# A change to a kernel

A Trainium2 kernel in Tile. Each change is traced through the code before it is run; then its result is given, and at the end why.

## The inputs

From the reference program:

~~~python
D_MODEL = 1024
BATCH = 1
SEQ = 512
DEPTH = 2
BLOCK = 128
HEAD_DIM = 64
N_HEADS_FOX = 16
N_HEADS_DIL = 16
WIDTH_FOX = N_HEADS_FOX * HEAD_DIM
WIDTH_DIL = N_HEADS_DIL * HEAD_DIM
DIL_PATTERNS = ((128, 1), (512, 4), (2048, 16))
N_HEADS_RET = 4
RET_QK_DIM = 256
RET_V_DIM = 512
RET_CHUNK = 128
ROT_BASE = 10000.0
EPS = 1e-6
NEG = -1e30
N_EVEN = (DEPTH + 1) // 2
N_ODD = DEPTH // 2
EVEN_IN = 4 * WIDTH_FOX + N_HEADS_FOX + 4 * WIDTH_DIL
EVEN_MIX = WIDTH_FOX + WIDTH_DIL
ODD_IN = 2 * N_HEADS_RET * RET_QK_DIM + 2 * N_HEADS_RET * RET_V_DIM
ODD_MIX = N_HEADS_RET * RET_V_DIM
kernel_name = "hybrid_fox_dilated_retention_trunk"
f32 = jnp.float32
_drawn_inputs = setup_inputs
def setup_inputs(seed: int = 0) -> dict:
    key = jax.random.key(seed)
    ks = jax.random.split(key, 12)
    x = jax.random.normal(ks[0], (BATCH, SEQ, D_MODEL), f32)
    even_norm = 1.0 + 0.02 * jax.random.normal(ks[1], (N_EVEN, D_MODEL), f32)
    even_w_in = jax.random.normal(ks[2], (N_EVEN, D_MODEL, EVEN_IN), f32) * D_MODEL ** -0.5
    even_b_f = jax.random.uniform(ks[3], (N_EVEN, N_HEADS_FOX), f32, 1.0, 5.0)
    even_w_out = jax.random.normal(ks[4], (N_EVEN, EVEN_MIX, D_MODEL), f32) * EVEN_MIX ** -0.5
    odd_norm = 1.0 + 0.02 * jax.random.normal(ks[5], (N_ODD, D_MODEL), f32)
    odd_w_in = jax.random.normal(ks[6], (N_ODD, D_MODEL, ODD_IN), f32) * D_MODEL ** -0.5
    odd_w_out = jax.random.normal(ks[7], (N_ODD, ODD_MIX, D_MODEL), f32) * ODD_MIX ** -0.5
    final_norm = 1.0 + 0.02 * jax.random.normal(ks[8], (D_MODEL,), f32)
    return {"x": x, "even_norm": even_norm, "even_w_in": even_w_in, "even_b_f": even_b_f,
            "even_w_out": even_w_out, "odd_norm": odd_norm, "odd_w_in": odd_w_in,
            "odd_w_out": odd_w_out, "final_norm": final_norm}
def setup_inputs(seed=0):
    import zlib
    import numpy as np
    out = dict(_drawn_inputs(seed))
    spreads = {}
    factors = {'even_norm': 6.559,
     'final_norm': 8.992,
     'odd_norm': 8.0,
     'odd_w_in': 2.768,
     'odd_w_out': 2.772}
    for name, (base, spread) in spreads.items():
        noise = np.random.default_rng([zlib.crc32(name.encode()), seed]).standard_normal(out[name].shape)
        drawn = base * np.exp(spread * noise) if base else spread * noise
        out[name] = __import__('jax').numpy.asarray(drawn.astype(out[name].dtype))
    for name, factor in factors.items():
        out[name] = (out[name] * factor).astype(out[name].dtype)
    return out
~~~

## The kernel

This version passes the check below. Lines that stand in the diff are not repeated here, as marked.

~~~python
from contextlib import ExitStack
import numpy as np
import concourse.bass as bass
from concourse import mybir
from concourse._compat import with_exitstack
F32 = mybir.dt.float32
F32R = mybir.dt.float32r
AF = mybir.ActivationFunctionType
ALU = mybir.AluOpType
PSUM = bass.MemoryType.PSUM
P = 128
S = 512
D = 1024
KT = D // P
NT = S // P
EPS = 1e-6
MASKED = 1e30
OFF = (0, 128, 384, 768)
OFFT = (0, 512, 896, 1152)
TRI = 1280
def _tables():
    p = np.arange(P)[:, None]
    g = np.arange(S)[None, :]
    ident = np.eye(P, dtype=np.float32)
    d = p - g + 384
    mult = ((d >= 0) & (d <= 128)).astype(np.int64)
    mult += (d >= 0) & (d % 4 == 0)
    mult += (d >= 0) & (d % 16 == 0)
    dil = np.where(mult > 0, -np.log(np.maximum(mult, 1).astype(np.float64)), MASKED).astype(np.float32)
    causal = np.where(np.arange(P)[None, :] <= p, 0.0, MASKED).astype(np.float32)
    half = 128
    inv = (np.float32(1.0) / (np.float32(10000.0) ** np.linspace(0.0, 1.0, half, dtype=np.float32))).astype(np.float32)
    ang = (np.arange(S, dtype=np.float32)[None, :] * inv[:, None]).astype(np.float32)
    rot = np.stack([np.cos(ang.astype(np.float64)), np.sin(ang.astype(np.float64))], axis=1).astype(np.float32)
    lg = np.log1p(-np.power(np.float32(2.0), np.float32(-5.0) - np.arange(4, dtype=np.float32))).astype(np.float32)
    rel = (g - p).astype(np.float64)
    dec = np.where(rel[:, None, :] >= 0,
                   np.exp(lg.astype(np.float64)[None, :, None] * np.maximum(rel, 0.0)[:, None, :]),
                   0.0) / 16.0
    return {"ident": ident, "dil": dil, "causal": causal, "rot": rot, "dec": dec.astype(np.float32)}
@with_exitstack
def trunk(ctx: ExitStack, tc, x, even_norm, even_w_in, even_b_f, even_w_out,
          odd_norm, odd_w_in, odd_w_out, final_norm, ident_d, dil_d, causal_d, rot_d, dec_d, out):
    nc = tc.nc
    pe, act, dve, pool = nc.tensor, nc.scalar, nc.vector, nc.gpsimd
    dma = nc.sync.dma_start
    keep = ctx.enter_context(tc.tile_pool(name="keep", bufs=1))
    wp = ctx.enter_context(tc.tile_pool(name="wp", bufs=3))
    sm = ctx.enter_context(tc.tile_pool(name="sm", bufs=4))
    pp = ctx.enter_context(tc.tile_pool(name="pp", bufs=3, space=PSUM))
    ps_s = ctx.enter_context(tc.tile_pool(name="ps_s", bufs=2, space=PSUM))
    ps_t = ctx.enter_context(tc.tile_pool(name="ps_t", bufs=2, space=PSUM))
    ps_o = ctx.enter_context(tc.tile_pool(name="ps_o", bufs=1, space=PSUM))
    def r32(ap):
        return ap.bitcast(F32)
    xres = keep.tile([P, NT, D], F32, name="xres")
    xT = keep.tile([P, 2, KT, S], F32R, name="xT")
    xsrc = x[0].rearrange("(t p) d -> p t d", p=P)
    for t in range(NT):
# ... lines 60 to 79 stand in the diff
            dve.tensor_tensor(lo, src, r32(hi), ALU.subtract)
# ... lines 81 to 87 stand in the diff
            for k in range(4):
                kt = 4 * q + k
# ... lines 90 to 148 stand in the diff
    with ExitStack() as l0:
        cst = l0.enter_context(tc.tile_pool(name="cst0", bufs=1))
        qp = l0.enter_context(tc.tile_pool(name="qp", bufs=5))
        gp = l0.enter_context(tc.tile_pool(name="gp", bufs=2))
        ap_ = l0.enter_context(tc.tile_pool(name="ap", bufs=4))
        dil = cst.tile([P, S], F32, name="dil")
        dma(out=dil, in_=dil_d)
        causal = cst.tile([P, P], F32, name="causal")
        dma(out=causal, in_=causal_d)
        bf = cst.tile([16, 1], F32, name="bf")
        dma(out=bf, in_=even_b_f.rearrange("o h -> h o"))
        c_th = cst.tile([P, NT, 16], F32, name="c_th")
# ... lines 161 to 167 stand in the diff
            l = cst.tile([P, KT, 16], F32R, name="fwl")
            split(h, l, raw)
            pf = pp.tile([P, S], F32, tag="p", name="pfa")
            for kt in range(KT):
                three(pf[0:16, :], h[:, kt, :], l[:, kt, :], xT[:, 0, kt, :], xT[:, 1, kt, :], kt == 0, kt == KT - 1)
            z = ap_.tile([16, S], F32, tag="y", name="fz", bufs=1)
            act.activation(z, pf[0:16, :], AF.Identity, bias=bf, scale=1.0)
            zt = ps_t.tile([P, NT, 16], F32, tag="t", name="ps_zt")
            for t in range(NT):
                pe.transpose(zt[:, t, :], z[:, t * P:(t + 1) * P], ident[0:16, 0:16])
            def tl(n):
                return cst.tile([P, NT * 16], F32, tag=n, name=n)
            zz = tl("f_z")
            dve.tensor_copy(zz, zt.rearrange("p t h -> p (t h)"))
            nz = tl("f_nz")
            dve.tensor_scalar(nz, zz, -1.0, None, ALU.mult)
            na = tl("f_na")
            dve.tensor_tensor(na, zz, nz, ALU.min)
            e = tl("f_e")
            act.activation(e, na, AF.Exp)
            den = tl("f_den")
            dve.tensor_scalar(den, e, 2.0, None, ALU.add)
            rec = tl("f_rec")
            dve.reciprocal(rec, den)
            s = tl("f_s")
            dve.tensor_tensor(s, e, rec, ALU.mult)
            s2 = tl("f_s2")
            dve.tensor_tensor(s2, s, s, ALU.mult)
            pol = tl("f_pol")
            dve.tensor_scalar(pol, s2, 1.0 / 21.0, None, ALU.mult)
            for n in (19, 17, 15, 13, 11, 9, 7, 5, 3):
                dve.scalar_tensor_tensor(pol, pol, 1.0 / n, s2, ALU.add, ALU.mult)
            dve.scalar_tensor_tensor(pol, pol, 1.0, s, ALU.add, ALU.mult)
            mz = tl("f_mz")
            dve.tensor_scalar(mz, zz, 0.0, None, ALU.min)
            lf = tl("f_lf")
            dve.scalar_tensor_tensor(lf, pol, -2.0, mz, ALU.mult, ALU.add)
            lt = ps_t.tile([16, S], F32, tag="t", name="ps_lt")
            for t in range(NT):
# ... lines 207 to 213 stand in the diff
            for t in range(NT):
# ... lines 215 to 223 stand in the diff
                dma(out=r32(qb[64:128, :, :]), in_=r32(qa[64:128, :, :]))
                dma(out=r32(qb[0:64, 0, :]), in_=r32(qa[64:128, 1, :]))
# ... lines 226 to 333 stand in the diff
        ap1 = l1.enter_context(tc.tile_pool(name="ap1", bufs=2))
        rot = cst.tile([P, 2, S], F32, name="rot")
        dma(out=rot, in_=rot_d)
# ... lines 337 to 411 stand in the diff
    import numpy as _np
    import concourse.bacc as _bacc
    import concourse.tile as _tile
    from concourse import mybir as _mybir
    from concourse.bass_utils import run_bass_kernel_spmd as _run
    nc = _bacc.Bacc("TRN2", target_bir_lowering=False, num_devices=1)
    arrays, args = {}, []
    named = [(name, _np.ascontiguousarray(inputs[name])) for name in _INS] + list(_tables().items())
    for name, a in named:
        arrays[f"in_{name}_dram"] = a
        args.append(nc.dram_tensor(f"in_{name}_dram", a.shape, _mybir.dt.from_np(a.dtype), kind="ExternalInput").ap())
    for i, (shape, dtype) in enumerate(_OUTS):
        dt = _mybir.dt.from_np(_np.dtype(dtype))
        args.append(nc.dram_tensor(f"out_{i}_dram", shape, dt, kind="ExternalOutput").ap())
    with _tile.TileContext(nc) as tc:
        trunk(tc, *args)
    r = _run(nc, [arrays], core_ids=[0])
    got = tuple(r.results[0][f"out_{i}_dram"] for i in range(len(_OUTS)))
    return got[0]
~~~

## The check

Each version is built for the chip and then run in the instruction-level simulator with its race detector on. The run must end, and the outputs must be finite and agree with the reference within bounds. A version can fail by a data race, a semaphore race, a deadlock, NaN or inf, wrong values, a read of memory that it has not written, or a refusal by the build. The simulator fills memory that was never written with NaN and refuses most reads of bytes that still belong to an earlier tile. Tile gives a tile its slot at its first write; tiles of one tag take their slots in the order in which the code first writes them, while other ready work may be reordered; a deadlock over slots is found when the kernel is built.

## Change 1, to the kernel above

~~~diff
--- before.py
+++ after.py
@@ -60,20 +60,26 @@
         dma(out=xres[:, t, :], in_=xsrc[:, t, :])
     ident = keep.tile([P, P], F32, name="ident")
     dma(out=ident, in_=ident_d)
-    eps = keep.tile([P, 1], F32, name="eps")
-    pool.memset(eps, EPS)
     def norm_gain(g_row):
         g = keep.tile([P, D], F32, tag="gain", name="gain")
         dma(out=g, in_=g_row.partition_broadcast(P))
         return g
+    def rstd_of(v):
+        sd = sm.tile([P, 1], F32, tag="sd", name="sd")
+        act.activation(sd, v, AF.Sqrt)
+        r = sm.tile([P, 1], F32, tag="rs", name="rs")
+        dve.reciprocal(r, sd)
+        e = sm.tile([P, 1], F32, tag="re", name="re")
+        dve.scalar_tensor_tensor(e, r, v, r, ALU.mult, ALU.mult)
+        dve.tensor_scalar(e, e, -0.5, 1.5, ALU.mult, ALU.add)
+        dve.tensor_tensor(r, r, e, ALU.mult)
+        return r
     def rms(t, gain, dst):
         ss = sm.tile([P, 1], F32, tag="ss", name="ss")
         act.activation(dst, xres[:, t, :], AF.Square, accum_out=ss)
-        sd = sm.tile([P, 1], F32, tag="sd", name="sd")
-        act.activation(sd, ss, AF.Sqrt, bias=eps, scale=1.0 / D)
-        rs = sm.tile([P, 1], F32, tag="rs", name="rs")
-        dve.reciprocal(rs, sd)
-        dve.scalar_tensor_tensor(dst, xres[:, t, :], rs, gain, ALU.mult, ALU.mult)
+        v = sm.tile([P, 1], F32, tag="var", name="var")
+        dve.tensor_scalar(v, ss, 1.0 / D, EPS, ALU.mult, ALU.add)
+        dve.scalar_tensor_tensor(dst, xres[:, t, :], rstd_of(v), gain, ALU.mult, ALU.mult)
     def split(hi, lo, src, scale=1.0):
         act.activation(hi, src, AF.Copy, scale=scale)
         if scale == 1.0:
@@ -81,7 +87,7 @@
         else:
             dve.scalar_tensor_tensor(lo, src, scale, r32(hi), ALU.mult, ALU.subtract)
     def norm_transpose(t, gain):
-        xn = sm.tile([P, D], F32, tag="xn", name="xn", bufs=2)
+        xn = wp.tile([P, D], F32, tag="raw", name="xn")
         rms(t, gain, xn)
         for q in range(2):
             ps = ps_t.tile([P, 4, P], F32, tag="t", name="ps_xt")
@@ -90,59 +96,125 @@
                 pe.transpose(ps[:, k, :], xn[:, kt * P:(kt + 1) * P], ident)
             dst = xT[:, :, 4 * q:4 * q + 4, t * P:(t + 1) * P]
             split(dst[:, 0], dst[:, 1], ps)
-    def weights(src, deinterleave=False):
-        kt, n = src.shape[0] // P, src.shape[1]
-        raw = wp.tile([P, kt, n], F32, tag="raw", name="w_raw")
-        dma(out=raw, in_=src.rearrange("(k p) c -> p k c", p=P))
-        h = wp.tile([P, kt, n], F32R, tag="wh", name="w_h")
-        l = wp.tile([P, kt, n], F32R, tag="wl", name="w_l")
-        if deinterleave:
-            r = raw.rearrange("p k (f two) -> p k two f", two=2)
-            h4 = h.rearrange("p k (two f) -> p k two f", two=2)
-            l4 = l.rearrange("p k (two f) -> p k two f", two=2)
-            for e in range(2):
-                split(h4[:, :, e], l4[:, :, e], r[:, :, e])
-        else:
-            split(h, l, raw)
-        return h, l
+    plan, loaded, ready = [], [], []
+    def load_next():
+        if plan:
+            src, de = plan.pop(0)
+            raw = wp.tile([P, src.shape[0] // P, src.shape[1]], F32, tag="raw", name="w_raw")
+            dma(out=raw, in_=src.rearrange("(k p) c -> p k c", p=P))
+            loaded.append((raw, de))
+    def split_next():
+        if loaded:
+            raw, de = loaded.pop(0)
+            shape = list(raw.shape)
+            h = wp.tile(shape, F32R, tag="wh", name="w_h")
+            l = wp.tile(shape, F32R, tag="wl", name="w_l")
+            if de:
+                r = raw.rearrange("p k (f two) -> p k two f", two=2)
+                h4 = h.rearrange("p k (two f) -> p k two f", two=2)
+                l4 = l.rearrange("p k (two f) -> p k two f", two=2)
+                for e in range(2):
+                    split(h4[:, :, e], l4[:, :, e], r[:, :, e])
+            else:
+                split(h, l, raw)
+            ready.append((h, l))
+        load_next()
+    def weights():
+        split_next()
+        return ready.pop(0)
+    MM = 0.216
     def three(ps, ah, al, bh, bl, first, last):
         pe.matmul(ps, lhsT=ah, rhs=bh, start=first, stop=False)
         pe.matmul(ps, lhsT=ah, rhs=bl, start=False, stop=False)
         pe.matmul(ps, lhsT=al, rhs=bh, start=False, stop=last)
-    def proj_features(w, c0, deinterleave=False):
-        ps = [pp.tile([P, S], F32, tag="p", name=f"pf{b}") for b in range(2)]
-        for kc in range(2):
-            h, l = weights(w[kc * 512:(kc + 1) * 512, c0:c0 + 256], deinterleave)
-            for b in range(2):
-                for k in range(4):
-                    kt = kc * 4 + k
-                    cs = slice(b * P, (b + 1) * P)
-                    three(ps[b], h[:, k, cs], l[:, k, cs], xT[:, 0, kt, :], xT[:, 1, kt, :],
-                          kt == 0, kt == KT - 1)
-        return ps
-    def proj_tokens(w, c0):
-        ps = [pp.tile([P, 2, 256], F32, tag="p", name=f"pt{b}") for b in range(2)]
-        for kc in range(2):
-            h, l = weights(w[kc * 512:(kc + 1) * 512, c0:c0 + 256])
-            for t in range(NT):
-                for k in range(4):
-                    kt = kc * 4 + k
-                    ts_ = slice(t * P, (t + 1) * P)
-                    three(ps[t // 2][:, t % 2, :], xT[:, 0, kt, ts_], xT[:, 1, kt, ts_], h[:, k, :], l[:, k, :],
-                          kt == 0 and t % 2 == 0, kt == KT - 1 and t % 2 == 1)
-        return ps
-    def out_proj(yh, yl, w, r0, nk):
-        for cq in range(2):
-            ws = [weights(w[r0 + 256 * i:r0 + 256 * (i + 1), cq * 512:(cq + 1) * 512]) for i in range(nk // 2)]
-            for t in range(NT):
-                ps = pp.tile([P, 512], F32, tag="p", name="po")
-                for k in range(nk):
-                    h, l = ws[k // 2]
-                    ts_ = slice(t * P, (t + 1) * P)
-                    three(ps, yh[:, k, ts_], yl[:, k, ts_], h[:, k % 2, :], l[:, k % 2, :], k == 0, k == nk - 1)
-                xr = xres[:, t, cq * 512:(cq + 1) * 512]
-                dve.tensor_tensor(xr, ps, xr, ALU.add)
-    win = even_w_in[0]
+    def proj_features(w, c0, done, deinterleave=False):
+        chunks = [(w[kc * 512:(kc + 1) * 512, c0:c0 + 256], deinterleave) for kc in range(2)]
+        def work():
+            ps = [pp.tile([P, S], F32, tag="p", name=f"pf{b}") for b in range(2)]
+            for kc in range(2):
+                h, l = weights()
+                for b in range(2):
+                    for k in range(4):
+                        kt = kc * 4 + k
+                        cs = slice(b * P, (b + 1) * P)
+                        three(ps[b], h[:, k, cs], l[:, k, cs], xT[:, 0, kt, :], xT[:, 1, kt, :],
+                              kt == 0, kt == KT - 1)
+                        if kt == KT - 1:
+                            done(b, ps[b])
+                        yield 3 * MM
+        return chunks, work(), 48 * MM
+    def proj_tokens(w, c0, done):
+        chunks = [(w[kc * 512:(kc + 1) * 512, c0:c0 + 256], False) for kc in range(2)]
+        def work():
+            ps = [pp.tile([P, 2, 256], F32, tag="p", name=f"pt{b}") for b in range(2)]
+            for kc in range(2):
+                h, l = weights()
+                for t in range(NT):
+                    for k in range(4):
+                        kt = kc * 4 + k
+                        ts_ = slice(t * P, (t + 1) * P)
+                        three(ps[t // 2][:, t % 2, :], xT[:, 0, kt, ts_], xT[:, 1, kt, ts_], h[:, k, :], l[:, k, :],
+                              kt == 0 and t % 2 == 0, kt == KT - 1 and t % 2 == 1)
+                        if kt == KT - 1 and t % 2 == 1:
+                            done(t // 2, ps[t // 2])
+                        yield 1.5 * MM
+        return chunks, work(), 48 * MM
+    def out_proj(y, w, r0, nk, by_tile=None):
+        nc_ = nk // 2
+        chunks = [(w[r0 + 256 * i:r0 + 256 * (i + 1), cq * 512:(cq + 1) * 512], False)
+                  for cq in range(2) for i in range(nc_)]
+        def one(t, cq, ws):
+            yh, yl = y()
+            ps = pp.tile([P, 512], F32, tag="p", name="po")
+            for k in range(nk):
+                h, l = ws[k // 2]
+                ts_ = slice(t * P, (t + 1) * P)
+                three(ps, yh[:, k, ts_], yl[:, k, ts_], h[:, k % 2, :], l[:, k % 2, :], k == 0, k == nk - 1)
+                if k == nk - 1:
+                    xr = xres[:, t, cq * 512:(cq + 1) * 512]
+                    dve.tensor_tensor(xr, ps, xr, ALU.add)
+                yield 3 * MM
+        def work():
+            if by_tile is None:
+                for cq in range(2):
+                    ws = [weights() for _ in range(nc_)]
+                    for t in range(NT):
+                        yield from one(t, cq, ws)
+            else:
+                ws = [[weights() for _ in range(nc_)] for cq in range(2)]
+                for t in range(NT):
+                    for cq in range(2):
+                        yield from one(t, cq, ws[cq])
+                    by_tile(t)
+        return chunks, work(), 24 * nk * MM
+    def interleave(steps, fillers):
+        total = sum(f[2] for f in fillers)
+        spent, n = 0.0, len(steps)
+        flow = (c for f in fillers for c in f[1])
+        for i, step in enumerate(steps):
+            step()
+            while spent < total * (i + 1) / n - 0.3:
+                c = next(flow, None)
+                if c is None:
+                    break
+                spent += c
+        for _ in flow:
+            pass
+    win, win1 = even_w_in[0], odd_w_in[0]
+    late, R = {}, []
+    for hd in range(4):
+        r = dict(hd=hd)
+        qk = [proj_features(win1, c0 + 256 * hd, lambda b, ps, r=r, n=n: late["rotate"](r, n)(b, ps), True)
+              for n, c0 in (("k", 1024), ("q", 0))]
+        v, g = ([proj_tokens(win1, c0 + 512 * hd + 256 * c, lambda b, ps, r=r, n=n, c=c: late[n](r, c)(b, ps))
+                 for c in range(2)] for n, c0 in (("v", 2048), ("g", 4096)))
+        r["proj"] = v + g + qk if hd == 0 else qk + g + v
+        r["out"] = out_proj(lambda r=r: r["y"], odd_w_out[0], 512 * hd, 4,
+                            by_tile=(lambda t: late["final"](t)) if hd == 3 else None)
+        R.append(r)
+    fillers1 = R[0]["proj"] + [f for n in range(4) for f in (([R[n - 1]["out"]] if n else [])
+                                                             + (R[n + 1]["proj"] if n < 3 else []))] + [R[3]["out"]]
+    plan1 = [c for f in fillers1 for c in f[0]]
     gain0 = norm_gain(even_norm[0])
     for t in range(NT):
         norm_transpose(t, gain0)
@@ -161,7 +233,7 @@
         c_dram = l0.enter_context(tc.tile_pool(name="cdram", bufs=1, space=bass.MemoryType.DRAM)).tile(
             [16, S], F32, name="c_dram")
         def forget_gates():
-            c_hs = ap_.tile([16, S], F32, tag="bias", name="c_hs", bufs=1)
+            c_hs = ap_.tile([16, S], F32, tag="bias", name="c_hs", bufs=3)
             raw = cst.tile([P, KT, 16], F32, name="fw")
             dma(out=raw, in_=win[:, 4096:4112].rearrange("(k p) c -> p k c", p=P))
             h = cst.tile([P, KT, 16], F32R, name="fwh")
@@ -207,7 +279,7 @@
                 pe.transpose(lt[:, t * P:(t + 1) * P], lf[:, t * 16:(t + 1) * 16], ident)
             lfs = ap_.tile([16, S], F32, tag="tmp", name="lfs", bufs=1)
             dve.tensor_copy(lfs, lt)
-            zero = ap_.tile([16, S], F32, tag="cs", name="zero16", bufs=1)
+            zero = ap_.tile([16, S], F32, tag="cs", name="zero16", bufs=2)
             pool.memset(zero, 0.0)
             dve.tensor_tensor_scan(c_hs, lfs, zero, 0.0, ALU.add, ALU.add)
             ct = ps_t.tile([P, NT, 16], F32, tag="t", name="ps_ct")
@@ -215,9 +287,19 @@
                 pe.transpose(ct[:, t, :], c_hs[:, t * P:(t + 1) * P], ident[0:16, 0:16])
             dve.tensor_scalar(c_th, ct, -1.0, None, ALU.mult)
             dma(out=c_dram, in_=c_hs)
-        def qk_heads(ps, is_q):
-            res = []
-            if is_q:
+        def evac_k(store):
+            def done(b, ps):
+                ka = qp.tile([P, S], F32R, tag="k", name="ka", bufs=6)
+                kb = qp.tile([P, S], F32R, tag="k", name="kb", bufs=6)
+                kl = qp.tile([P, S], F32R, tag="kl", name="kl", bufs=1)
+                split(ka, kl, ps)
+                dma(out=r32(kb[64:128, :]), in_=r32(kl[64:128, :]))
+                dma(out=r32(kb[0:64, :]), in_=r32(ka[64:128, :]))
+                dma(out=r32(ka[64:128, :]), in_=r32(kl[0:64, :]))
+                store.extend([ka, kb])
+            return done
+        def evac_q(store):
+            def done(b, ps):
                 qa = qp.tile([P, 2, S], F32R, tag="q", name="qa")
                 qb = qp.tile([P, 2, S], F32R, tag="q", name="qb")
                 split(qa[:, 0, :], qa[:, 1, :], ps, scale=-0.125)
@@ -226,108 +308,157 @@
                 dma(out=r32(qb[0:64, 1, :]), in_=r32(qa[64:128, 0, :]))
                 dma(out=r32(qa[64:128, 0, :]), in_=r32(qa[0:64, 1, :]))
                 dma(out=r32(qa[64:128, 1, :]), in_=r32(qa[0:64, 0, :]))
-                return qa, qb
-            ka = qp.tile([P, S], F32R, tag="k", name="ka")
-            kb = qp.tile([P, S], F32R, tag="k", name="kb")
-            kl = qp.tile([P, S], F32R, tag="kl", name="kl", bufs=1)
-            split(ka, kl, ps)
-            dma(out=r32(kb[64:128, :]), in_=r32(ka[64:128, :]))
-            dma(out=r32(kb[0:64, :]), in_=r32(kl[64:128, :]))
-            dma(out=r32(ka[64:128, :]), in_=r32(kl[0:64, :]))
-            return ka, kb
-        def group_proj(base):
-            g = {}
-            v = gp.tile([P, NT, 4, P], F32R, tag="v", name="v")
-            for b, ps in enumerate(proj_tokens(win, base["v"])):
+                store.extend([qa, qb])
+            return done
+        def evac_v(store):
+            def done(b, ps):
+                if b == 0:
+                    store.append(gp.tile([P, NT, 4, P], F32R, tag="v", name="v"))
                 src = ps.rearrange("p t (h d) -> p t h d", d=64)
-                vv = v[:, 2 * b:2 * b + 2]
-                for hd in range(4):
-                    hi = slice(0, 64) if hd % 2 == 0 else slice(64, 128)
-                    lo = slice(64, 128) if hd % 2 == 0 else slice(0, 64)
-                    split(vv[:, :, hd, hi], vv[:, :, hd, lo], src[:, :, hd, :])
-            g["v"] = v
-            g["k"] = [t for ps in proj_features(win, base["k"]) for t in qk_heads(ps, False)]
-            g["q"] = [t for ps in proj_features(win, base["q"]) for t in qk_heads(ps, True)]
-            gate = gp.tile([P, 2, S], F32, tag="gate", name="gate")
-            for b, ps in enumerate(proj_features(win, base["g"])):
-                dve.tensor_copy(gate[:, b, :], ps)
-            act.activation(gate, gate, AF.Silu)
-            g["g"] = gate
-            return g
-        def head_attention(q, k, v, hd, bias):
-            st = sm.tile([P, 3, NT], F32, tag="st", name="st")
-            pr = []
-            for i in range(NT):
+                vv = store[0][:, 2 * b:2 * b + 2]
+                split(vv[:, :, 0::2, 0:64], vv[:, :, 0::2, 64:128], src[:, :, 0::2, :])
+                split(vv[:, :, 1::2, 64:128], vv[:, :, 1::2, 0:64], src[:, :, 1::2, :])
+            return done
+        def evac_gate(store):
+            def done(b, ps):
+                if b == 0:
+                    store.append(gp.tile([P, 2, S], F32, tag="gate", name="gate"))
+                dve.tensor_copy(store[0][:, b, :], ps)
+                if b == 1:
+                    act.activation(store[0], store[0], AF.Silu)
+            return done
+        def softmax_block(hs, i):
+            n = P * (i + 1)
+            q, k = hs["q"], hs["k"]
+            ps = ps_s.tile([P, S], F32, tag="s", name="ps_s")
+            qs = slice(i * P, (i + 1) * P)
+            pe.matmul(ps[:, 0:n], lhsT=q[:, 0, qs], rhs=k[:, 0:n], start=True, stop=False)
+            pe.matmul(ps[:, 0:n], lhsT=q[:, 1, qs], rhs=k[:, 0:n], start=False, stop=True)
+            st = sm.tile([P, 3], F32, tag="st", name="st", bufs=8)
+            pi = ap_.tile([P, n], F32, tag=f"p{i}", name="pi", bufs=2)
+            dve.tensor_tensor_reduce(pi[:, 0:n], ps[:, 0:n], hs["bias"](i), 1.0, 3e38, ALU.add, ALU.min,
+                                     st[:, 0:1])
+            act.activation(pi[:, 0:n], pi[:, 0:n], AF.Exp, bias=st[:, 0:1], scale=-1.0, accum_out=st[:, 1:2])
+            dve.reciprocal(st[:, 2:3], st[:, 1:2])
+            pool.tensor_scalar(pi[:, 0:n], pi[:, 0:n], st[:, 2:3], 1.0, ALU.mult, ALU.mult)
+            hs["p"][i] = pi
+        def transpose_block(hs, j):
+            n = S - P * j
+            pt = ps_t.tile([P, S], F32, tag="t", name="ps_pt")
+            for i in range(j, NT):
+                pe.transpose(pt[:, (i - j) * P:(i - j + 1) * P], hs["p"][i][:, j * P:(j + 1) * P], ident)
+            th = ap_.tile([P, S], F32R, tag="pth", name="pth", bufs=3)
+            tl = ap_.tile([P, S], F32R, tag="ptl", name="ptl", bufs=3)
+            split(th[:, 0:n], tl[:, 0:n], pt[:, 0:n])
+            hs["pt"][j] = th, tl
+        def pv_block(hs, j):
+            n = S - P * j
+            if j == 0:
+                hs["o"] = ps_o.tile([P, S], F32, tag="o", name="ps_o")
+            po, v = hs["o"], hs["v"][:, j, hs["hd"], :]
+            th, tl = hs["pt"][j]
+            pe.matmul(po[:, j * P:S], lhsT=v, rhs=th[:, 0:n], start=(j == 0), stop=False)
+            pe.matmul(po[:, j * P:S], lhsT=v, rhs=tl[:, 0:n], start=False, stop=(j == NT - 1))
+        def finish_head(hs):
+            g, (pair, e), po = hs["g"], divmod(hs["hd"], 2), hs["o"]
+            if e == 0:
+                g["y"] = ap_.tile([P, S], F32, tag="y", name="y", bufs=1)
+                g["tmp"] = ap_.tile([P, S], F32, tag="tmp", name="tmp", bufs=1)
+                if pair == 0:
+                    g["yh"] = gp.tile([P, 2, S], F32R, tag="yh", name="yh")
+                    g["yl"] = gp.tile([P, 2, S], F32R, tag="yl", name="yl")
+            y, tmp = g["y"], g["tmp"]
+            stay, move = (slice(0, 64), slice(64, 128)) if e == 0 else (slice(64, 128), slice(0, 64))
+            act.activation(tmp[stay, :], po[move, :], AF.Copy)
+            dve.tensor_tensor(y[stay, :], po[stay, :], tmp[stay, :], ALU.add)
+            if e == 1:
+                pool.tensor_tensor(y, y, g["gate"][0][:, pair, :], ALU.mult)
+                split(g["yh"][:, pair, :], g["yl"][:, pair, :], y)
+        def fox_bias(head):
+            made = {}
+            def make(i):
+                if "cs" not in made:
+                    made["cs"] = ap_.tile([P, S], F32, tag="cs", name="cs", bufs=2)
+                    dma(out=made["cs"], in_=c_dram[head, :].partition_broadcast(P))
                 n = P * (i + 1)
-                ps = ps_s.tile([P, S], F32, tag="s", name="ps_s")
-                qs = slice(i * P, (i + 1) * P)
-                pe.matmul(ps[:, 0:n], lhsT=q[:, 0, qs], rhs=k[:, 0:n], start=True, stop=False)
-                pe.matmul(ps[:, 0:n], lhsT=q[:, 1, qs], rhs=k[:, 0:n], start=False, stop=True)
-                pi = ap_.tile([P, S], F32, tag="p", name="pi")
-                dve.tensor_tensor_reduce(pi[:, 0:n], ps[:, 0:n], bias(i), 1.0, 3e38, ALU.add, ALU.min,
-                                         st[:, 0, i:i + 1])
-                act.activation(pi[:, 0:n], pi[:, 0:n], AF.Exp, bias=st[:, 0, i:i + 1], scale=-1.0,
-                               accum_out=st[:, 1, i:i + 1])
-                dve.reciprocal(st[:, 2, i:i + 1], st[:, 1, i:i + 1])
-                pool.tensor_scalar(pi[:, 0:n], pi[:, 0:n], st[:, 2, i:i + 1], 1.0, ALU.mult, ALU.mult)
-                pr.append(pi)
-            po = ps_o.tile([P, S], F32, tag="o", name="ps_o")
-            for j in range(NT):
-                n = S - P * j
-                pt = ps_t.tile([P, S], F32, tag="t", name="ps_pt")
-                for i in range(j, NT):
-                    pe.transpose(pt[:, (i - j) * P:(i - j + 1) * P], pr[i][:, j * P:(j + 1) * P], ident)
-                th = ap_.tile([P, S], F32R, tag="pth", name="pth", bufs=3)
-                tl = ap_.tile([P, S], F32R, tag="ptl", name="ptl", bufs=3)
-                split(th[:, 0:n], tl[:, 0:n], pt[:, 0:n])
-                pe.matmul(po[:, j * P:S], lhsT=v[:, j, hd, :], rhs=th[:, 0:n], start=(j == 0), stop=False)
-                pe.matmul(po[:, j * P:S], lhsT=v[:, j, hd, :], rhs=tl[:, 0:n], start=False, stop=(j == NT - 1))
-            return po
-        def group_attention(g, bias_of):
-            yh = gp.tile([P, 2, S], F32R, tag="yh", name="yh")
-            yl = gp.tile([P, 2, S], F32R, tag="yl", name="yl")
-            for pair in range(2):
-                y = ap_.tile([P, S], F32, tag="y", name="y", bufs=1)
-                tmp = ap_.tile([P, S], F32, tag="tmp", name="tmp", bufs=1)
-                for e in range(2):
-                    hd = 2 * pair + e
-                    po = head_attention(g["q"][hd], g["k"][hd], g["v"], hd, bias_of(hd))
-                    keep_, move = (slice(0, 64), slice(64, 128)) if e == 0 else (slice(64, 128), slice(0, 64))
-                    act.activation(tmp[keep_, :], po[move, :], AF.Copy)
-                    dve.tensor_tensor(y[keep_, :], po[keep_, :], tmp[keep_, :], ALU.add)
-                pool.tensor_tensor(y, y, g["g"][:, pair, :], ALU.mult)
-                split(yh[:, pair, :], yl[:, pair, :], y)
-            return yh, yl
-        def fox_bias(head):
-            cs = ap_.tile([P, S], F32, tag="cs", name="cs", bufs=1)
-            dma(out=cs, in_=c_dram[head, :].partition_broadcast(P))
-            bias = ap_.tile([P, TRI], F32, tag="bias", name="bias", bufs=1)
-            for i in range(NT):
-                n = P * (i + 1)
-                ct = c_th[:, i, head:head + 1]
-                row = bias[:, OFF[i]:OFF[i] + n]
-                pool.tensor_scalar(row, cs[:, 0:n], 1.0, ct, ALU.mult, ALU.add)
+                row = ap_.tile([P, S], F32, tag="bias", name="bias", bufs=3)
+                pool.tensor_scalar(row[:, 0:n], made["cs"][:, 0:n], 1.0, c_th[:, i, head:head + 1],
+                                   ALU.mult, ALU.add)
                 pool.tensor_tensor(row[:, n - P:n], row[:, n - P:n], causal, ALU.add)
-            return lambda i: bias[:, OFF[i]:OFF[i] + P * (i + 1)]
+                made[i] = row[:, 0:n]
+            return make, made.__getitem__
         def dil_bias(head):
-            return lambda i: dil[:, 384 - P * i:S]
-        groups = []
-        for j in range(4):
-            groups.append((dict(q=4112 + 256 * j, k=5136 + 256 * j, v=6160 + 256 * j, g=7184 + 256 * j),
-                           dil_bias, 0, 1024 + 256 * j))
-        for j in range(4):
-            groups.append((dict(q=256 * j, k=1024 + 256 * j, v=2048 + 256 * j, g=3072 + 256 * j),
-                           fox_bias, 4 * j, 256 * j))
-        for n, (base, bias, h0, r0) in enumerate(groups):
-            if n == 3:
-                forget_gates()
-            g = group_proj(base)
-            yh, yl = group_attention(g, lambda hd: bias(h0 + hd))
-            out_proj(yh, yl, even_w_out[0], r0, 2)
-    win1 = odd_w_in[0]
-    gain1 = norm_gain(odd_norm[0])
-    for t in range(NT):
-        norm_transpose(t, gain1)
+            return (lambda i: None), (lambda i: dil[:, 384 - P * i:S])
+        G = []
+        for base, bias, h0, r0 in (
+                [((4112 + 256 * j, 5136 + 256 * j, 6160 + 256 * j, 7184 + 256 * j), dil_bias, 0, 1024 + 256 * j)
+                 for j in range(4)] +
+                [((256 * j, 1024 + 256 * j, 2048 + 256 * j, 3072 + 256 * j), fox_bias, 4 * j, 256 * j)
+                 for j in range(4)]):
+            g = dict(q=[], k=[], v=[], gate=[], r0=r0, heads=[])
+            cq, ck, cv, cg = base
+            g["proj"] = [proj_tokens(win, cv, evac_v(g["v"])), proj_features(win, cg, evac_gate(g["gate"])),
+                         proj_features(win, ck, evac_k(g["k"])), proj_features(win, cq, evac_q(g["q"]))]
+            g["out"] = out_proj(lambda g=g: (g["yh"], g["yl"]), even_w_out[0], r0, 2)
+            for hd in range(4):
+                make, get = bias(h0 + hd)
+                g["heads"].append(dict(g=g, hd=hd, make=make, bias=get, p={}, pt={}))
+            G.append(g)
+        heads = [h for g in G for h in g["heads"]]
+        def gates():
+            forget_gates()
+            yield 6.0
+        def last_tile(t):
+            if t == 0:
+                late["gain1"] = norm_gain(odd_norm[0])
+            norm_transpose(t, late["gain1"])
+        G[7]["out"] = out_proj(lambda: (G[7]["yh"], G[7]["yl"]), even_w_out[0], G[7]["r0"], 2, by_tile=last_tile)
+        order = []
+        for n in range(8):
+            f = []
+            if n == 2:
+                f.append(([], gates(), 6.0))
+            nxt = G[n + 1]["proj"] if n < 7 else []
+            f += nxt[:1]
+            if n:
+                f.append(G[n - 1]["out"])
+            f += nxt[1:]
+            order.append(f)
+        for f in G[0]["proj"] + [f for fs in order for f in fs] + [G[7]["out"]]:
+            plan.extend(f[0])
+        plan.extend(plan1)
+        def step(hn, k):
+            def go():
+                ahead = 4 * hn + k + 2
+                if ahead < 4 * len(heads) and hn < len(heads):
+                    heads[ahead // 4]["make"](3 - ahead % 4)
+                if hn < len(heads):
+                    hs = heads[hn]
+                    hs["q"], hs["k"] = hs["g"]["q"][hs["hd"]], hs["g"]["k"][hs["hd"]]
+                    hs["v"] = hs["g"]["v"][0]
+                    softmax_block(hs, 3 - k)
+                if 0 <= hn - 1 < len(heads):
+                    transpose_block(heads[hn - 1], k)
+                if k == 0:
+                    if 0 <= hn - 2:
+                        pv_block(heads[hn - 2], 3)
+                        finish_head(heads[hn - 2])
+                elif 0 <= hn - 1 < len(heads):
+                    pv_block(heads[hn - 1], k - 1)
+            return go
+        load_next()
+        load_next()
+        split_next()
+        for f in G[0]["proj"]:
+            for _ in f[1]:
+                pass
+        for n in range(8):
+            steps = [step(hn, k) for hn in range(4 * n, 4 * n + 4) for k in range(4)]
+            if n == 7:
+                steps += [step(32, k) for k in range(4)] + [step(33, 0)]
+            interleave(steps, order[n])
+        for _ in G[7]["out"][1]:
+            pass
     with ExitStack() as l1:
         cst = l1.enter_context(tc.tile_pool(name="cst1", bufs=1))
         hp = l1.enter_context(tc.tile_pool(name="hp", bufs=1))
@@ -337,75 +468,101 @@
         cos, sin = rot[:, 0, :], rot[:, 1, :]
         dec = cst.tile([P, 4, S], F32, name="dec")
         dma(out=dec, in_=dec_d)
-        def rotated(c0, tag):
-            x1, x2 = proj_features(win1, c0, deinterleave=True)
-            hi = hp.tile([P, 2, S], F32R, tag=tag + "h", name=tag + "h", bufs=1)
-            lo = hp.tile([P, 2, S], F32R, tag=tag + "l", name=tag + "l", bufs=1)
-            t = [ap1.tile([P, S], F32, tag=f"rt{i}", name=f"rt{i}", bufs=1) for i in range(4)]
-            dve.tensor_tensor(t[0], x1, cos, ALU.mult)
-            dve.tensor_tensor(t[2], x1, sin, ALU.mult)
-            dve.tensor_tensor(t[1], x2, sin, ALU.mult)
-            dve.tensor_tensor(t[3], x2, cos, ALU.mult)
-            pool.tensor_tensor(t[0], t[0], t[1], ALU.subtract)
-            pool.tensor_tensor(t[2], t[2], t[3], ALU.add)
-            split(hi[:, 0, :], lo[:, 0, :], t[0])
-            split(hi[:, 1, :], lo[:, 1, :], t[2])
-            return hi, lo
-        for hd in range(4):
-            vh = hp.tile([P, NT, S], F32R, tag="vh", name="vh")
-            vl = hp.tile([P, NT, S], F32R, tag="vl", name="vl")
-            for c in range(2):
+        def rotate_done(r, which):
+            def done(b, ps):
+                if b == 0:
+                    r["t"] = [ap1.tile([P, S], F32, tag=f"rt{i}", name=f"rt{i}", bufs=1) for i in range(4)]
+                    dve.tensor_tensor(r["t"][0], ps, cos, ALU.mult)
+                    dve.tensor_tensor(r["t"][2], ps, sin, ALU.mult)
+                    return
+                t = r["t"]
+                hi = hp.tile([P, 2, S], F32R, tag=which + "h", name=which + "h")
+                lo = hp.tile([P, 2, S], F32R, tag=which + "l", name=which + "l")
+                dve.tensor_tensor(t[1], ps, sin, ALU.mult)
+                dve.tensor_tensor(t[3], ps, cos, ALU.mult)
+                pool.tensor_tensor(t[0], t[0], t[1], ALU.subtract)
+                pool.tensor_tensor(t[2], t[2], t[3], ALU.add)
+                split(hi[:, 0, :], lo[:, 0, :], t[0])
+                split(hi[:, 1, :], lo[:, 1, :], t[2])
+                r[which] = hi, lo
+            return done
+        def v_done(r, c):
+            def done(b, ps):
+                if b == 0 and c == 0:
+                    r["v"] = (hp.tile([P, NT, S], F32R, tag="vh", name="vh"),
+                              hp.tile([P, NT, S], F32R, tag="vl", name="vl"))
                 cs = slice(256 * c, 256 * (c + 1))
-                for b, ps in enumerate(proj_tokens(win1, 2048 + 512 * hd + 256 * c)):
-                    split(vh[:, 2 * b:2 * b + 2, cs], vl[:, 2 * b:2 * b + 2, cs], ps)
-            gate = hp.tile([P, NT, S], F32, tag="gate1", name="gate1", bufs=2)
-            for c in range(2):
+                split(r["v"][0][:, 2 * b:2 * b + 2, cs], r["v"][1][:, 2 * b:2 * b + 2, cs], ps)
+            return done
+        def g_done(r, c):
+            def done(b, ps):
+                if b == 0 and c == 0:
+                    r["g"] = hp.tile([P, NT, S], F32, tag="gate1", name="gate1", bufs=2)
                 cs = slice(256 * c, 256 * (c + 1))
-                for b, ps in enumerate(proj_tokens(win1, 4096 + 512 * hd + 256 * c)):
-                    dve.tensor_copy(gate[:, 2 * b:2 * b + 2, cs], ps)
-            act.activation(gate, gate, AF.Silu)
-            kh, kl = rotated(1024 + 256 * hd, "k")
-            qh, ql = rotated(256 * hd, "q")
-            ah = hp.tile([P, TRI], F32R, tag="ah", name="ah")
-            al = hp.tile([P, TRI], F32R, tag="al", name="al")
-            for j in range(NT):
-                n = S - P * j
-                ps = ps_s.tile([P, S], F32, tag="s", name="ps_a")
-                for e in range(2):
-                    three(ps[:, 0:n], kh[:, e, j * P:(j + 1) * P], kl[:, e, j * P:(j + 1) * P],
-                          qh[:, e, j * P:S], ql[:, e, j * P:S], e == 0, e == 1)
-                a = ap1.tile([P, S], F32, tag="a", name="a")
-                dve.tensor_tensor(a[:, 0:n], ps[:, 0:n], dec[:, hd, 0:n], ALU.mult)
-                split(ah[:, OFFT[j]:OFFT[j] + n], al[:, OFFT[j]:OFFT[j] + n], a[:, 0:n])
-            yh = hp.tile([P, 4, S], F32R, tag="y1h", name="y1h")
-            yl = hp.tile([P, 4, S], F32R, tag="y1l", name="y1l")
-            for i in range(NT):
-                po = ps_o.tile([P, S], F32, tag="o", name="ps_r")
-                for j in range(i + 1):
-                    c = OFFT[j] + (i - j) * P
-                    three(po, ah[:, c:c + P], al[:, c:c + P], vh[:, j, :], vl[:, j, :], j == 0, j == i)
-                stt = sm.tile([P, 6], F32, tag="bn", name="bn")
-                dve.bn_stats(stt, po)
-                mv = sm.tile([P, 2], F32, tag="mv", name="mv")
-                dve.bn_aggr(mv, stt)
-                sd = sm.tile([P, 1], F32, tag="sd", name="sd1")
-                act.activation(sd, mv[:, 1:2], AF.Sqrt, bias=eps, scale=1.0)
-                rs = sm.tile([P, 1], F32, tag="rs", name="rs1")
-                dve.reciprocal(rs, sd)
-                yn = ap1.tile([P, S], F32, tag="yn", name="yn")
-                dve.tensor_scalar(yn, po, mv[:, 0:1], rs, ALU.subtract, ALU.mult)
-                pool.tensor_tensor(yn, yn, gate[:, i, :], ALU.mult)
-                pt = ps_t.tile([P, 4, P], F32, tag="t", name="ps_yt")
-                for k in range(4):
-                    pe.transpose(pt[:, k, :], yn[:, k * P:(k + 1) * P], ident)
-                split(yh[:, :, i * P:(i + 1) * P], yl[:, :, i * P:(i + 1) * P], pt)
-            out_proj(yh, yl, odd_w_out[0], 512 * hd, 4)
-    gainf = norm_gain(final_norm)
-    dst = out[0].rearrange("(t p) d -> p t d", p=P)
-    for t in range(NT):
-        o = sm.tile([P, D], F32, tag="xn", name="o", bufs=2)
-        rms(t, gainf, o)
-        dma(out=dst[:, t, :], in_=o)
+                dve.tensor_copy(r["g"][:, 2 * b:2 * b + 2, cs], ps)
+                if b == 1 and c == 1:
+                    act.activation(r["g"], r["g"], AF.Silu)
+            return done
+        def scores(r, j):
+            n = S - P * j
+            (kh, kl), (qh, ql) = r["k"], r["q"]
+            if j == 0:
+                r["a"] = (hp.tile([P, TRI], F32R, tag="ah", name="ah"), hp.tile([P, TRI], F32R, tag="al", name="al"))
+            ps = ps_s.tile([P, S], F32, tag="s", name="ps_a")
+            for e in range(2):
+                three(ps[:, 0:n], kh[:, e, j * P:(j + 1) * P], kl[:, e, j * P:(j + 1) * P],
+                      qh[:, e, j * P:S], ql[:, e, j * P:S], e == 0, e == 1)
+            a = ap1.tile([P, S], F32, tag="a", name="a")
+            dve.tensor_tensor(a[:, 0:n], ps[:, 0:n], dec[:, r["hd"], 0:n], ALU.mult)
+            split(r["a"][0][:, OFFT[j]:OFFT[j] + n], r["a"][1][:, OFFT[j]:OFFT[j] + n], a[:, 0:n])
+        def retain(r, i):
+            (ah, al), (vh, vl) = r["a"], r["v"]
+            po = ps_o.tile([P, S], F32, tag="o", name="ps_r")
+            for j in range(i + 1):
+                c = OFFT[j] + (i - j) * P
+                three(po, ah[:, c:c + P], al[:, c:c + P], vh[:, j, :], vl[:, j, :], j == 0, j == i)
+            stt = sm.tile([P, 6], F32, tag="bn", name="bn")
+            dve.bn_stats(stt, po)
+            mv = sm.tile([P, 2], F32, tag="mv", name="mv")
+            dve.bn_aggr(mv, stt)
+            v = sm.tile([P, 1], F32, tag="var", name="var1")
+            dve.tensor_scalar(v, mv[:, 1:2], EPS, None, ALU.add)
+            yn = ap1.tile([P, S], F32, tag="yn", name="yn")
+            dve.tensor_scalar(yn, po, mv[:, 0:1], rstd_of(v), ALU.subtract, ALU.mult)
+            pool.tensor_tensor(yn, yn, r["g"][:, i, :], ALU.mult)
+            r["yn", i] = yn
+        def y_block(r, i):
+            if i == 0:
+                r["y"] = (hp.tile([P, 4, S], F32R, tag="y1h", name="y1h"), hp.tile([P, 4, S], F32R, tag="y1l", name="y1l"))
+            pt = ps_t.tile([P, 4, P], F32, tag="t", name="ps_yt")
+            for k in range(4):
+                pe.transpose(pt[:, k, :], r["yn", i][:, k * P:(k + 1) * P], ident)
+            split(r["y"][0][:, :, i * P:(i + 1) * P], r["y"][1][:, :, i * P:(i + 1) * P], pt)
+        def steps_of(r):
+            f = [(scores, 0), (scores, 1), (retain, 0), (scores, 2), (retain, 1), (y_block, 0), (scores, 3),
+                 (retain, 2), (y_block, 1), (retain, 3), (y_block, 2), (y_block, 3)]
+            return [lambda fn=fn, i=i: fn(r, i) for fn, i in f]
+        late.update(rotate=rotate_done, v=v_done, g=g_done)
+        for f in R[0]["proj"]:
+            for _ in f[1]:
+                pass
+        for n in range(4):
+            fill = []
+            if n:
+                fill.append(R[n - 1]["out"])
+            if n < 3:
+                fill += R[n + 1]["proj"]
+            interleave(steps_of(R[n]), fill)
+        dst = out[0].rearrange("(t p) d -> p t d", p=P)
+        def final(t):
+            if t == 0:
+                late["gain"] = norm_gain(final_norm)
+            o = wp.tile([P, D], F32, tag="raw", name="o")
+            rms(t, late["gain"], o)
+            dma(out=dst[:, t, :], in_=o)
+        late["final"] = final
+        for _ in R[3]["out"][1]:
+            pass
 _INS = ['x', 'even_norm', 'even_w_in', 'even_b_f', 'even_w_out', 'odd_norm', 'odd_w_in', 'odd_w_out', 'final_norm']
 _OUTS = [((1, 512, 1024), 'float32')]
 def kernel(**inputs):
~~~

### Trace

1. The diff, hunk by hunk.
 - The `eps` tile goes; `rstd_of` adds tags `sd`, `rs`, `re`, and `rms` adds `var`, all in `sm`.
 - `xn` moves to tag `raw` of `wp` (3 slots).
 - `weights` becomes a queue (`plan`, `loaded`, `ready`) over tags `raw`, `wh`, `wl`.
 - Projections and `out_proj` become generators; `out_proj` gains `by_tile`; `interleave` mixes fillers with attention steps.
 - `forget_gates`: tag `bias` goes to 3 slots and `cs` to 2; its `fz` (`y`, bufs=1) and `lfs` (`tmp`, bufs=1) stay.
 - K evacuation swaps which half of `kb` holds hi and lo; `k` has 6 slots.
 - Attention is split into step functions over tags `p0`..`p3`, `t`, `s`, `o`, `y`, `tmp`.
 - Retention is split the same way; the last output projection calls `final` per tile.

2. `rstd_of`: r = 1/sqrt(v), e = 1.5 - 0.5·r·v·r, r·e, which is one Newton step. `v` is written by `tensor_scalar(v, ss, 1.0 / D, EPS, ...)` before the Sqrt reads it. In the retention path v = var + EPS. Operands are [P,1] in SBUF and legal for VectorE. The `eps` reads disappear with the tile. This closes.

3. K layout: does the swap break the scores of the odd head? `qb` rows 0:64 hold (lo, hi) in planes 0 and 1, and rows 64:128 hold (hi, lo). New `kb` is hi in rows 0:64 and lo in 64:128. Plane 0 gives qlo·khi + qhi·klo and plane 1 gives qhi·khi + qlo·klo. All four products are present once. `ka[64:128]` is read into `kb[0:64]` before `kl[0:64]` overwrites it, and Tile orders that write after the read. No fault here.

4. V layout: `0::2` heads put hi in columns 0:64 and lo in 64:128, odd heads the reverse. `finish_head` adds the `move` rows to the `stay` rows of `po`, so hi and lo sum for both parities. This is sound.

5. Queue order: `plan` is filled with `G[0]["proj"]`, then each `order[n]`, then `G[7]["out"]`, then `plan1`. Consumption runs in that same order, and in layer 1 `R[0]["proj"]`, then out n-1 and proj n+1, then `R[3]["out"]`, matching `fillers1`. Each `weights()` splits one chunk ahead of the one it returns. An ordinary `out_proj` with nk=4 holds 2 chunks plus 1 ahead, which is 3 of 3 slots of `wh`. It fits.

6. Is `forget_gates` safe inside the interleave at n=2? `order[2]` begins with `gates()`. Total filler is 6 + 4·10.4 + 10.4, about 57.8; after step 0 the quota is 57.8/16 - 0.3, about 3.3, so `gates()` is traced straight after `step(8, 0)`. That step ends with `finish_head(heads[6])`: hd=2, e=0, so it takes the single `y` and `tmp` slots and writes only rows 0:64. The tile is used again by `finish_head(heads[7])`, traced in `step(9, 0)`.

7. Following it: `fz` has tag `y`, bufs=1, so its first write waits for head 6's `y` to be released, hence for `finish_head(heads[7])`. That needs the PV matmuls of head 7, j=1..3, which need `transpose_block(heads[7], 1..3)`, traced in `step(8, 1)` to `step(8, 3)`. Their `pt` tiles have tag `t` in `ps_t`, and so does `zt`, traced earlier. `zt`'s first write, `pe.transpose(zt[:, t, :], z[...])`, reads `fz`.

8. Can the later `pt` tiles overtake `zt`? Tiles of one tag are first written in code order, so `pt` for head 7, j=1 comes after `zt`. The cycle is then: `fz` waits on `y`, `y` waits on head 7's finish, the finish waits on `pt`, `pt` waits behind `zt`, `zt` waits on `fz`. No line breaks it. A second tie of the same kind exists through `lfs` on tag `tmp`.

9. The last projection: `R[3]["out"]` has nk=4 and a `by_tile`, so nc_=2. The line `ws = [[weights() for _ in range(nc_)] for cq in range(2)]` takes four chunks, each [P,2,512], all read in every trip t=0..3. `wp` has bufs=3 and the `wh` call gives no override. Chunks 0, 1, 2 take the three slots; chunk 3 needs one of them released.

10. Could reordered matmuls free chunk 0 first? (t0,cq0) completes. (t0,cq1) does k=0,1 with chunk 2 and stops at k=2, holding one `p` slot of 3. (t1,cq0) completes; (t1,cq1) stops and holds a second. (t2,cq0) completes; (t2,cq1) stops and holds the third. (t3,cq0), the last reader of chunks 0 and 1, finds no `p` slot, and (t3,cq1) still needs chunk 2. Chunk 3 never gets a slot. Even full freedom of order leaves this stuck.

11. By contrast `G[7]["out"]` with nk=2 holds two chunks plus one ahead, three slots. `xn` on `raw` shares with loads already traced and is released by its transposes. `yn` (2 slots) has two tiles live at most: retain 0, 1, then `y_block` 0 before retain 2. These close.

12. `p{i}` with 2 slots: the `p3` of head hn+1 needs the one of head hn-1, last read in `transpose_block(hn-1, 3)` at `step(hn, 3)`, traced before. The bias rows are made two steps ahead, three slots, enough.

13. Weighing: the arithmetic of steps 2 to 4 holds. Slot cycles remain in two places, one over `y` or `tmp` with `t` around `forget_gates`, one over four live `wh`/`wl` tiles on three slots. The second does not depend on any schedule, and both are slot waits that the build resolves before any value exists. The forecast is a deadlock found when the kernel is built.

Verdict before the run: it deadlocks (chance of passing: 3 in 100).

### Result

The version deadlocked.

~~~text
DeadlockException: Deadlock detected!
Tile gain_10228 (needed by I-10229, InstDMACopy from kernel.py::65) is waiting for a slot of tag 'gain' (without tag= or offset=, a tile's tag is its name) of pool 'keep' (bufs=1); all of that tag's slots are held by gain_6406.
Tile fz_1981 (needed by I-1982, InstActivation from kernel.py::246) is waiting for a slot of tag 'y' of pool 'ap' (bufs=1); all of that tag's slots are held by y_1945.
Tile v_2178 (needed by I-2179, InstActivation from kernel.py::84) is waiting for a slot of tag 'v' (without tag= or offset=, a tile's tag is its name) of pool 'gp' (bufs=2); all of that tag's slots are held by v_1334, v_686.
Tile pi_2193 (needed by I-2194, InstCustomDveAnt from kernel.py::339) is waiting for a slot of tag 'p3' of pool 'ap' (bufs=2); all of that tag's slots are held by pi_1749, pi_1929.
Tile po_2242 (needed by I-2243, InstMatmult from kernel.py::127) is waiting for a slot of tag 'p' of pool 'pp' (bufs=3); all of that tag's slots are held by pfa_1956, pt0_2057, pt1_2058.
Tile ps_s_2294 (needed by I-2295, InstMatmult from kernel.py::335) is waiting for a slot of tag 's' of pool 'ps_s' (bufs=2); all of that tag's slots are held by ps_s_2189, ps_s_2254.
Tile w_h_2369 (needed by I-2371, InstActivation from kernel.py::84) is waiting for a slot of tag 'wh' of pool 'wp' (bufs=3); all of that tag's slots are held by w_h_2148, w_h_2236, w_h_2312.
Tile w_raw_2429 (needed by I-2430, InstDMACopy from kernel.py::104) is waiting for a slot of tag 'raw' of pool 'wp' (bufs=3); all of that tag's slots are held by w_raw_2240, w_raw_2316, w_raw_2373.
If the tiles on a line above must be live at the same time, raise bufs= for their tag or give some of them another tag.
  line 583, in kernel: with _tile.TileContext(nc) as tc:
~~~

## Trying a fix

Steps 6 to 8 found this: fz_1981 waits on tag 'y', held by y_1945, while pfa_1956 holds one 'p' slot. Step 9 found the four-chunk 'wh' fault. Unnoticed: `out` of group n-1 can read `yh[:, 1]` before `step(4n+1, 0)` writes it.

~~~diff
--- before.py
+++ after.py
@@ -176,9 +176,11 @@
                 yield 3 * MM
         def work():
-            if by_tile is None:
+            if by_tile is None or nc_ > 1:
                 for cq in range(2):
                     ws = [weights() for _ in range(nc_)]
                     for t in range(NT):
                         yield from one(t, cq, ws)
+                        if by_tile is not None and cq == 1:
+                            by_tile(t)
             else:
                 ws = [[weights() for _ in range(nc_)] for cq in range(2)]
@@ -417,8 +419,8 @@
         for n in range(8):
             f = []
+            nxt = G[n + 1]["proj"] if n < 7 else []
+            f += nxt[:1]
             if n == 2:
                 f.append(([], gates(), 6.0))
-            nxt = G[n + 1]["proj"] if n < 7 else []
-            f += nxt[:1]
             if n:
                 f.append(G[n - 1]["out"])
@@ -457,5 +459,7 @@
             if n == 7:
                 steps += [step(32, k) for k in range(4)] + [step(33, 0)]
-            interleave(steps, order[n])
+            cut = 1 if n < 7 else 0
+            interleave(steps[:5], order[n][:cut])
+            interleave(steps[5:], order[n][cut:])
         for _ in G[7]["out"][1]:
             pass
~~~

The first five steps of each group now carry only the V projection. Gates and the previous group's output projection follow `finish_head` of its last head, so `y` and `tmp` are free and `yh` is complete. `R[3]["out"]` holds two weight chunks plus one ahead, in three slots. Weight order and SBUF totals stay unchanged. Redistributed fillers still fit six `k` and five `q` slots by count. The remaining risk is an untraced value fault or build refusal. Chance of passing: 82 in 100.

The patched version passed the check.

The run confirms the three mends together; none was tested alone, and the patched version was not run on a chip. The patch cures the slot circle. It gives up mixing `gates()` and `out` into a group's first five steps, and the per-tile overlap of `final` with both column halves. "The first five steps of each group now carry only the V projection" fails at n=7, where they carry no filler. Another place for `fz` and `lfs` is tags `cs` and `bias`, unused by attention before head 16.

## Why change 1 failed

The rule comes from the check's text: tiles of one tag are first written in code order. A block traced between two steps is therefore safe only if each slot it borrows is free by then, or is freed by work that does not queue behind it. Before the change, `forget_gates()` ran between whole groups, when `y` and `tmp` were free.

The trace missed a second rule, which the code gives and no run tested alone: a read waits only for writes traced before it. At n=1 the quota after four steps is 51.84/4 - 0.3 = 12.66, above the 10.37 of the V projection, so `out_proj` reads pair 1 of `yh` before `finish_head` of head 3 is traced. At n=7 `out` is the only filler and reads that pair after the second step. In the original kernel `out_proj` was called after `group_attention` had returned.

On a chip. The build stops while the instructions are being ordered, so no program exists and nothing reaches a chip.

The trace in hindsight. The forecast was right, and steps 6 to 8 decided it. Step 1 is wrong that `rstd_of` adds the tags `sd` and `rs`: both were in `sm` before the change, and `re` and `var` are the new ones. The four-chunk cycle of steps 9 and 10 holds by the code but was not shown alone; the patched version finishes one column half before it takes the next two chunks. Step 10's "Even full freedom of order leaves this stuck" and step 13's "does not depend on any schedule" go too far. That cycle too rests on the code order of first writes, here of tag `p`: if the four `cq` = 0 tiles were written first, their matmuls would free chunks 0 and 1. The early read of `yh` was missed by the trace and found with the fix. In the patched version it cannot come before the group's fifth step, which writes the missing half.

To carry over. When a code block is moved between interleaved steps, check each tag it borrows: whether tiles still in use hold all the tag's slots there, and whether the work that frees one queues behind the block on another shared tag. Check too that each part of a tile that it reads is written by code traced before it.
